# Transformer forward pass with softmax, Fourier, mLSTM and gated linear attention mixers

A Trainium2 kernel in raw Bass, and a series of changes to it. Each change is traced through the code, then its result is given.

`plan()` lays out a list of phases, and each engine's block walks that list with its own stage functions, so the four instruction streams run side by side. They are ordered only by named semaphores, most of whose thresholds `p.at` offsets by what earlier phases have raised; on the Vector engine `link` adds a wait after an instruction whose result the next one needs. Activations stay in SBUF buffers such as `resid`, `hT`, `big3`, `mixT` and `vtok`, `scr` is reused through several views, and all matmul output goes to the eight banks of `ps`. In the gated-linear-attention phase, eight streams (two directions, four heads) get their in-chunk scores masked into `amask`. `pe_odd` then sums the in-chunk term and four rounds of state products in bank `h`, while `dve_odd` updates `state` between rounds and evacuates the banks after `o_done`.

## The inputs

The reference program's inputs, by name, type and shape:

~~~text
x: float32 [1, 256, 1024]
c: float32 [1, 1024]
ctx: float32 [1, 256, 1024]
c_ctx: float32 [1024]
w_mod: float32 [2, 1024, 3072]
b_mod: float32 [2, 3072]
g_pre: float32 [2, 1024]
g_post: float32 [2, 1024]
w_in: float32 [2, 1024, 2816]
w_out: float32 [2, 1024, 1024]
sink: float32 [2, 8]
w_fourier: float32 [2, 4, 64, 64]
conv_w: float32 [2, 3, 256]
conv_b: float32 [2, 256]
c_2: float32 [1, 1024]
ctx_2: float32 [1, 256, 1024]
c_ctx_2: float32 [1024]
ada_w_2: float32 [2, 1024, 9216]
ada_b_2: float32 [2, 9216]
norm_g_2: float32 [2, 3, 1024]
ffn_w_in_2: float32 [2, 2, 1024, 5632]
ffn_w_out_2: float32 [2, 2, 2816, 1024]
even_w_in_2: float32 [1, 1024, 3088]
even_w_out_2: float32 [1, 1024, 1024]
diff_lambda_2: float32 [1, 4, 64]
diff_norm_g_2: float32 [1, 128]
mlstm_conv_w_2: float32 [1, 3, 512]
mlstm_conv_b_2: float32 [1, 512]
mlstm_gate_b_2: float32 [1, 4, 4]
mlstm_norm_g_2: float32 [1, 4, 128]
odd_w_in_2: float32 [1, 1024, 3104]
odd_w_out_2: float32 [1, 1024, 1024]
gla_w_gate_2: float32 [1, 2, 16, 512]
gla_b_gate_2: float32 [1, 2, 512]
gla_norm_g_2: float32 [1, 256]
final_g_2: float32 [1024]
~~~

## The kernel

This version passes the check below. Parts that the changes do not touch are left out, as marked.

~~~python
import math
from contextlib import ExitStack
import numpy as np
import concourse.bass as bass
from concourse import mybir
F32 = mybir.dt.float32
U32 = mybir.dt.uint32
ALU = mybir.AluOpType
ACT = mybir.ActivationFunctionType
AX = mybir.AxisListType
P = 128
D = 1024
KC = D // P
SEQ = 256
CTX = 256
NT = SEQ + CTX
TT = NT // P
DEPTH = 2
EPS = 1e-6
BANK = 512
HD = 64
HEADS = 8
Q_PER_KV = 4
PROJ1 = 2816
D_FF = 2816
FC = D_FF // P
EVEN_IN = 3088
ODD_IN = 3104
DA_HEADS = 4
ML_HEADS = 4
GLA_HEADS = 4
CHUNK = 64
LAM_INIT = 0.8 - 0.6 * math.exp(-0.3 * 0)
GLA_TAU = 16.0
RING = 4
SEG = 256
NEG = -1.0e30
def shape_constants():
    c = {}
    c["ident"] = np.eye(P, dtype=np.float32)
    freqs = HD // 4
    inv = np.power(np.float32(10000.0), -np.arange(freqs, dtype=np.float32) / np.float32(freqs)).astype(np.float32)
    t = np.arange(SEQ)
    pos = np.stack([t // 64, t % 64]).astype(np.float32)
    rope = np.zeros((P, 2, SEQ), np.float32)
    for p in range(P):
        axis, half, f = (p % 64) // 32, (p % 32) // 16, p % 16
        ang = (pos[axis] * inv[f]).astype(np.float32)
        rope[p, 0] = np.cos(ang)
        rope[p, 1] = np.sin(ang) * (-1.0 if half == 0 else 1.0)
    c["rope"] = rope.reshape(P, 2 * SEQ)
    a64 = 2 * np.pi * (np.outer(np.arange(64), np.arange(64)) % 64) / 64
    dftc = np.zeros((P, 2, P))
    for g in range(2):
        s = slice(64 * g, 64 * g + 64)
        dftc[s, 0, s] = np.cos(a64) / 8
        dftc[s, 1, s] = np.sin(a64) / 8
    c["dftc"] = dftc.reshape(P, 2 * P).astype(np.float32)
    an = 2 * np.pi * (np.outer(np.arange(SEQ), np.arange(SEQ)) % SEQ) / SEQ
    dftn = np.stack([np.cos(an), -np.sin(an)]) / 16
    c["dftn"] = dftn.reshape(2, 2, P, SEQ).transpose(2, 1, 0, 3).reshape(P, 4 * SEQ).astype(np.float32)
    q, k = np.arange(P)[:, None], np.arange(P)[None, :]
    c["wmask"] = np.stack([np.where(k <= q, 0, NEG), np.where(k >= q, 0, NEG)], 1).reshape(P, 2 * P).astype(np.float32)
    m = np.zeros((P, 2, 2, SEQ), np.float32)
    for tile in range(2):
        s = tile * P + np.arange(P)[:, None]
        tq = np.arange(SEQ)[None, :]
        m[:, 0, tile] = np.where(tq >= s, 0, NEG)
        m[:, 1, tile] = np.where(tq <= s, 0, NEG)
    c["mmask"] = m.reshape(P, 4 * SEQ)
    s, tq = np.arange(P)[:, None], np.arange(P)[None, :]
    same = s // CHUNK == tq // CHUNK
    g = np.stack([(tq >= s) & same, (tq <= s) & same], 1).astype(np.float32)
    c["gmask"] = np.repeat(g[:, :, None, :], 2, 2).reshape(P, 2 * SEQ)
    r = np.ones((P, 2, SEQ), np.float32)
    r[:, 0, 0::CHUNK] = 0
    r[:, 1, CHUNK - 1::CHUNK] = 0
    c["restart"] = r.reshape(P, 2 * SEQ)
    sel = np.zeros((P, 8, P), np.float32)
# ... lines 80 to 89 left out
CONST = shape_constants()
CONST_COLS = {}
# ... lines 92 to 95 left out
CONST_W = _at
class Phase:
    def __init__(self, kind, rises, **kw):
        self.kind, self.rises, self.kw, self.start = kind, rises, kw, {}
    def at(self, name, k=0):
        return self.start.get(name, 0) + k
def gemm_rises(n, per, banks=4):
    r = {"unit_done": n * per}
    for j in range(banks):
        r[f"bank_free{j}"] = len(range(j, n, banks))
    return r
def plan():
    ph = []
    def add(kind, rises, **kw):
        ph.append(Phase(kind, rises, **kw))
    def gemm(w, col0, n, evac, tok=(0, NT), src="hT", ks=(KC,), **kw):
        add("gemm", gemm_rises(n, len(ks)), w=w, col0=col0, n=n, evac=evac, tok=tok, src=src, ks=ks, **kw)
    def norm(mode, nt, n=0, **kw):
        add("norm", {"sq_ready": 8, "sq_used": 8, "ms_ready": 1, "rms_ready": 1, "normed": 8 * nt // SEQ,
                     "h_ready": 8 if mode == "pre" else 0}, mode=mode, nt=nt, n=n, **kw)
    def mod(block, l):
        segs = (3 if block == 0 else 9) * D // SEG
        add("mod", {"mod_rows": segs, "mod_cols": segs, "bank_free4": segs // 2, "bank_free5": segs // 2,
                    "bank_free6": segs}, block=block, l=l, segs=segs)
        add("modvec", {"mod_ready": 1}, block=block, l=l)
# ... lines 121 to 142 left out
        def ffn(i, nt):
            norm("pre", nt, block=1, l=l, n=2 * i)
            gemm(("ffn_w_in_2", l, i), 0, 2 * FC, "swiglu", tok=(0, nt))
            gemm(("ffn_w_out_2", l, i), 0, KC, "resid", tok=(0, nt), src="big", ks=(8, 8, 6), l=l, g=2 * i)
# ... lines 147 to 183 left out
def build_program(nc, t, const, out):
    phases, total = plan()
    seen = {}
    with ExitStack() as stack:
        def sb(name, shape, dt=F32):
            return stack.enter_context(nc.sbuf_tensor(name, shape, dt))
# ... lines 190 to 221 left out
        ps = stack.enter_context(nc.psum_tensor("ps", [P, 8, BANK], F32))
        sems = {}
        def S(name):
            if name not in sems:
                sems[name] = stack.enter_context(nc.semaphore(name))
            return sems[name]
        def up(ins, name, times=1):
            seen[name] = seen.get(name, 0) + times
            return ins.then_inc(S(name), 1)
        def C(name):
            a, n = CONST_COLS[name]
            return cst[:, a:a + n]
# ... lines 234 to 247 left out
        G_PRE, G_POST, NORM_G, FINAL_G = 32, 48, 64, 112
        CONV_W, CONV_B, MCONV_W, MCONV_B, DIFF_G, ML_G, GLA_G, GLA_B = 0, 12, 16, 28, 32, 33, 37, 39
        SWAP16 = [i ^ 16 for i in range(32)]
        block = stack.enter_context(nc.Block())
        def weight(key):
            w = t[key[0]]
            for i in key[1:]:
                w = w[i]
            return w
        def evacuated(eng, p):
            for b in range(8):
                if p.at(f"bank_free{b}"):
                    eng.wait_ge(S(f"bank_free{b}"), p.at(f"bank_free{b}"))
        def turns(eng, n, step):
            full = n // step
            if full > 1:
                with eng.Fori(0, full) as i:
                    yield i, range(step), full
            elif full == 1:
                yield 0, range(step), 1
            if n % step:
                yield full, range(n % step), 1
        def gemm_step(p):
            return 4
        def sp_setup(eng, p):
# ... lines 273 to 293 left out
            for g in range(2):
                for d in range(2):
                    at = 3072 + 8 * g + 4 * d
                    eng.dma_start(wgate[:, :, 64 * g + 32 * d:64 * g + 32 * d + 4], evw[:, :, at:at + 4],
                                  allow_slow_non_contiguous=True).then_inc(S("consts_in"), 16)
                    eng.dma_start(gateb[32 * d:32 * d + 4, g:g + 1], t["mlstm_gate_b_2"][8 * g + 4 * d:8 * g + 4 * d + 4, :],
                                  allow_slow_non_contiguous=True).then_inc(S("consts_in"), 16)
            odw = t["odd_w_in_2"][0].rearrange("(k p) n -> p k n", p=P)
            for d in range(2):
# ... lines 303 to 306 left out
        CONST_LOADS = 33
        def sp_load(eng, p):
            if p.kw["which"] == 0:
                for i, n in enumerate(("x", "ctx")):
                    eng.dma_start(xstage[:, 2 * i:2 * i + 2, :], t[n].rearrange("(a p) d -> p a d", p=P)).then_inc(S("tokens_in"), 16)
            else:
                eng.wait_ge(S("unit_done"), p.at("unit_done"))
                eng.dma_start(xstage[:, 2:4, :], t["ctx_2"].rearrange("(a p) d -> p a d", p=P)).then_inc(S("tokens_in"), 16)
# ... lines 315 to 340 left out
        def sp_store(eng, p):
            for tile in range(2):
                for half in range(2):
                    eng.wait_ge(S("out_sb"), 2 * tile + half + 1)
                    eng.dma_start(out[tile * P:(tile + 1) * P, half * 512:half * 512 + 512],
                                  vtok[:, tile, half * 512:half * 512 + 512]).then_inc(S("out_written"), 16)
            eng.wait_ge(S("out_written"), 64)
        mm, tr = nc.tensor.matmul, nc.tensor.transpose
        def pe_setup(eng, p):
            eng.wait_ge(S("consts_in"), 16 * CONST_LOADS)
            up(tr(ps[:, 0, 0:120], rows1[:, :], ident[0:120, 0:120]), "rows_T")
            up(tr(ps[:, 1, 0:47], rows2[:, :], ident[0:47, 0:47]), "rows_T")
# ... lines 353 to 385 left out
        def pe_norm(eng, p):
            nt = p.kw["nt"]
            evacuated(eng, p)
            for c in range(KC):
                eng.wait_ge(S("sq_ready"), p.at("sq_ready", c + 1))
                up(mm(ps[:, 7, 0:nt], onesPP, sq[:, c % 2, 0:nt], start=c == 0, stop=c == KC - 1), "sq_used")
# ... lines 392 to 417 left out
        def pe_store(eng, p):
            eng.wait_ge(S("normed"), p.at("normed"))
            for tile in range(2):
                for half in range(2):
                    for c in range(4):
                        last = tr(ps[:, 2 * tile + half, c * P:(c + 1) * P], hT[:, half * 4 + c, tile * P:(tile + 1) * P], ident)
                    up(last, "out_T")
        chain = {"dve": 0, "act": 0}
        act = nc.scalar.activation
        def alink(ins):
            chain["act"] += 1
            ins.then_inc(S("act_chain"), 1)
            nc.scalar.wait_ge(S("act_chain"), chain["act"])
        def act_setup(eng, p):
            eng.wait_ge(S("zeroed"), 6)
            eng.wait_ge(S("rows_sb"), 2)
            for blk in range(2):
                up(act(svec[:, blk, :, 0:2], cols1[:, 16 * blk:16 * blk + 16].rearrange("p (v k) -> p k v", v=2), ACT.Silu), "s_ready")
        def act_load(eng, p):
            a = 0 if p.kw["which"] == 0 else SEQ
            for c in range(1, KC, 2):
                eng.wait_ge(S("tokens_T"), p.at("tokens_T", c + 1))
                up(act(resid[:, c, a:NT], ps[:, c, a:NT], ACT.Copy), f"bank_free{c}")
        def act_norm(eng, p):
            nt, mode = p.kw["nt"], p.kw["mode"]
            src = hT if mode == "post" else resid
            evacuated(eng, p)
            eng.wait_ge(S("normed"), p.at("normed")) if p.at("normed") else None
            for c in range(KC):
                if c >= 2:
# ... lines 448 to 478 left out
        def gemm_out(k, j, n):
            if k["evac"] == "tok":
                return ps[:, j, :].rearrange("p (a n) -> p a n", n=P)
            return ps[:, j, 0:n]
        def gemm_dst(k, i, j, n):
            if k["evac"] == "tok":
                return vtok[:, :, bass.ds(i * (4 * P) + (k["dst"] + j * P), P)]
            if k["dst"] == "hT":
                return hT[:, :, :].rearrange("p c n -> p (c n)")[:, bass.ds(i * (4 * NT) + j * NT, n)]
            return big[:, bass.ds(i * (4 * NT) + (k["dst"] + j) * NT, n)]
        def act_store(eng, p):
            for g in (1, 3):
                eng.wait_ge(S("out_T"), g + 1)
                eng.wait_ge(S("out_sb"), g)
                up(act(vtok[:, g // 2, (g % 2) * 512:(g % 2) * 512 + 512], ps[:, g, :], ACT.Copy), "out_sb")
        V = nc.vector
        def link(ins):
            chain["dve"] += 1
            ins.then_inc(S("dve_chain"), 1)
            nc.vector.wait_ge(S("dve_chain"), chain["dve"])
        def dve_setup(eng, p):
# ... lines 500 to 508 left out
        def dve_load(eng, p):
            a = 0 if p.kw["which"] == 0 else SEQ
            for c in range(0, KC, 2):
                eng.wait_ge(S("tokens_T"), p.at("tokens_T", c + 1))
                up(V.tensor_copy(resid[:, c, a:NT], ps[:, c, a:NT]), f"bank_free{c}")
# ... lines 514 to 523 left out
        def dve_modvec(eng, p):
# ... lines 525 to 527 left out
            def gcol(at):
                return cols1[:, at:at + KC].unsqueeze(2).broadcast_to([P, KC, 2])
            T, A = modT[m], modA[m]
# ... lines 531 to 533 left out
            else:
                for i in range(3):
                    V.scalar_tensor_tensor(A[:, 2 * i], T[:, 24 * i + 8:24 * i + 16, :], 1.0, gcol(NORM_G + 24 * l + 8 * i), ALU.add, ALU.mult)
                    last = V.tensor_scalar(A[:, 2 * i + 1], T[:, 24 * i + 16:24 * i + 24, :], 1.0 if i == 1 else 0.5, None, ALU.mult)
            up(last, "mod_ready")
            eng.wait_ge(S("mod_ready"), p.at("mod_ready", 1))
        def dve_norm(eng, p):
# ... lines 541 to 547 left out
            for c in range(KC):
                for v in range(nt // SEQ):
                    cols = slice(v * SEQ, (v + 1) * SEQ)
                    if mode == "pre":
                        up(V.scalar_tensor_tensor(hT[:, c, cols], resid[:, c, cols], modA[m][:, 2 * p.kw["n"] if p.kw["block"] else 0, c, v:v + 1],
                                                  rstd[:, cols], ALU.mult, ALU.mult), "normed")
                    elif mode == "post":
                        link(V.scalar_tensor_tensor(hT[:, c, cols], hT[:, c, cols], modA[m][:, 1, c, v:v + 1], rstd[:, cols], ALU.mult, ALU.mult))
                        up(V.tensor_tensor(resid[:, c, cols], resid[:, c, cols], hT[:, c, cols], ALU.add), "normed")
                    else:
                        up(V.scalar_tensor_tensor(hT[:, c, cols], resid[:, c, cols], cols1[:, FINAL_G + c:FINAL_G + c + 1],
                                                  rstd[:, cols], ALU.mult, ALU.mult), "normed")
            eng.wait_ge(S("normed"), p.at("normed", 8 * (nt // SEQ)))
        def dve_gemm(eng, p):
            k = p.kw
            a, b = k["tok"]
            n = b - a
            per, u0 = len(k["ks"]), p.at("unit_done")
            for i, js, rounds in turns(eng, k["n"], gemm_step(p)):
                for j in js:
                    if k["evac"] != "resid" and (j % 2) != (k["evac"] == "swiglu"):
                        continue
                    eng.wait_ge(S("unit_done"), i * (4 * per) + (u0 + j * per + per))
                    if k["evac"] == "swiglu":
                        eng.wait_ge(S(f"bank_free{j - 1}"), p.at(f"bank_free{j - 1}") + i + 1)
                        up(V.tensor_tensor(big[:, bass.ds(i * (2 * NT) + (j // 2) * NT, n)], sg[:, j // 2, 0:n], ps[:, j, 0:n], ALU.mult),
                           f"bank_free{j}", rounds)
                    elif k["evac"] == "resid":
                        gate = modA[2 + k["l"]][:, :, :, :].rearrange("p s c v -> p (s c v)")
                        for v in range(n // SEQ):
                            cols = bass.ds(i * (4 * NT) + j * NT + v * SEQ, SEQ)
                            rs = resid[:, :, :].rearrange("p c n -> p (c n)")[:, cols]
                            at = (2 * k["g"] + 1) * KC * 2 + j * 2 + v
                            last = V.scalar_tensor_tensor(rs, ps[:, j, v * SEQ:(v + 1) * SEQ], gate[:, bass.ds(i * 8 + at, 1)], rs,
                                                          ALU.mult, ALU.add)
                        up(last, f"bank_free{j}", rounds)
                    else:
                        up(V.tensor_copy(gemm_dst(k, i, j, n), gemm_out(k, j, n)), f"bank_free{j}", rounds)
        def dve_store(eng, p):
            for g in (0, 2):
                eng.wait_ge(S("out_T"), g + 1)
                if g:
                    eng.wait_ge(S("out_sb"), g)
                up(V.tensor_copy(vtok[:, g // 2, (g % 2) * 512:(g % 2) * 512 + 512], ps[:, g, :]), "out_sb")
        probs = scr[:, 0:2048].rearrange("p (s k) -> p s k", k=512)
        probsT = scr[:, 2048:4096].rearrange("p (s b q) -> p s b q", s=2, b=4)
        dftU = scr[:, 4096:6144].rearrange("p (g k) -> p g k", k=512)
        dftF = scr[:, 6144:7168].rearrange("p (c n) -> p c n", n=NT)
        kswap = scr[:, 7168:7680]
        nmx, nm, rsum, esink = (small[:, 32 * i:32 * i + 32] for i in range(4))
        def items1(p):
            x = [(h, 0, 0, 4) for h in range(HEADS)]
            return x + ([(h, SEQ, SEQ, 2) for h in range(HEADS)] if p.kw["both"] else [])
        def pe_mix1(eng, p):
# ... lines 602 to 604 left out
            for c in range(2):
                for s in range(sets):
                    for a in range(2):
                        last = mm(ps[:, 2 * c + s, a * 256:a * 256 + 256], big3[:, 10 + c, s * SEQ + a * P:s * SEQ + a * P + P],
                                  C("dftc"), start=True, stop=True)
                    up(last, "dft1")
            eng.wait_ge(S("dft1_sb"), p.at("dft1_sb", 2 * sets))
# ... lines 612 to 690 left out
            def keep_T(i):
                h, q0, k0, kt = items[i]
                if i >= 2:
                    eng.wait_ge(S("pv_done"), p.at("pv_done", i - 1))
                for qt in range(2):
                    eng.wait_ge(S("probsT_done"), p.at("probsT_done", 2 * i + qt + 1))
                    up(act(probsT[:, i % 2, 0:kt, qt * P:qt * P + P], ps[:, 4 + qt, 0:kt * P].rearrange("p (b q) -> p b q", q=P), ACT.Copy),
                       "probsT_sb")
            for i in range(len(items)):
                exps(i)
                if i:
                    keep_T(i - 1)
            keep_T(len(items) - 1)
        def conv3(y, x, w, bias, nt, done=None):
            link(V.tensor_scalar(y[:, 0:nt], x[:, 0:nt], w(1), bias, ALU.mult, ALU.add))
            for s in range(nt // SEQ):
                a, b = s * SEQ, (s + 1) * SEQ
                link(V.scalar_tensor_tensor(y[:, a + 1:b], x[:, a:b - 1], w(0), y[:, a + 1:b], ALU.mult, ALU.add))
                ins = V.scalar_tensor_tensor(y[:, a:b - 1], x[:, a + 1:b], w(2), y[:, a:b - 1], ALU.mult, ALU.add)
                up(ins, done) if done and b == nt else link(ins)
        def rotary(chunks, n, tmp, name):
            shape = [P, n, SEQ]
            x, tmp = chunks[:, :, 0:SEQ], tmp.rearrange("p (c n) -> p c n", n=SEQ)
            link(V.stream_shuffle(tmp, x, SWAP16))
            link(V.tensor_tensor(tmp, tmp, ropeS.unsqueeze(1).broadcast_to(shape), ALU.mult))
            link(V.tensor_tensor(x, x, ropeC.unsqueeze(1).broadcast_to(shape), ALU.mult))
            up(V.tensor_tensor(x, x, tmp, ALU.add), name)
        def dve_mix1(eng, p):
            l, sets = p.kw["l"], 2 if p.kw["both"] else 1
            items, nt = items1(p), sets * SEQ
            hflat = hT[:, :, :].rearrange("p c n -> p (c n)")
            evacuated(eng, p)
            rotary(big3[:, 0:5], 5, hflat[:, 0:5 * SEQ], "roped")
            eng.wait_ge(S("roped"), p.at("roped", 1))
            V.tensor_copy(kswap[0:64, :], big3[64:128, 4, :])
            up(V.tensor_copy(kswap[64:128, :], big3[0:64, 4, :]), "k_swapped")
            for c in range(2):
                t_, y = hT[:, 4 + c, 0:nt], hT[:, 6 + c, 0:nt]
                link(V.tensor_tensor(t_, big3[:, 14 + c, 0:nt], big3[:, 18 + c, 0:nt], ALU.mult))
                conv3(y, t_, lambda tap: cols2[:, CONV_W + (l * 3 + tap) * 2 + c:CONV_W + (l * 3 + tap) * 2 + c + 1],
                      cols2[:, CONV_B + 2 * l + c:CONV_B + 2 * l + c + 1], nt)
                link(V.tensor_tensor(y, y, big3[:, 16 + c, 0:nt], ALU.mult))
            eng.wait_ge(S("gates_done"), p.at("gates_done", 1))
            up(V.tensor_tensor(mixT[:, 6:8, 0:nt], hT[:, 6:8, 0:nt], big3[:, 20:22, 0:nt], ALU.mult), "conv_done")
            for c in range(2):
                eng.wait_ge(S("dft3"), p.at("dft3", c + 1))
                up(V.tensor_tensor(mixT[:, 4 + c, 0:nt], ps[:, 6 + c, 0:nt], big3[:, 12 + c, 0:nt], ALU.mult), "dft3_gated")
            def maxima(i):
                h, q0, k0, kt = items[i]
                for qt in range(2):
                    n = 2 * i + qt
                    eng.wait_ge(S("scores_ready"), p.at("scores_ready", n + 1))
                    link(V.reduce_max(nmx[:, n:n + 1], ps[:, 2 * (i % 2) + qt, 0:kt * P], AX.X, negate=True))
                    up(V.tensor_scalar(nm[:, n:n + 1], nmx[:, n:n + 1], HD ** -0.5, nsink[:, l * HEADS + h:l * HEADS + h + 1],
                                       ALU.mult, ALU.min), "negmax_ready")
            def normalise(i):
                h, q0, k0, kt = items[i]
                for qt in range(2):
# ... lines 749 to 753 left out
                    up(V.tensor_scalar(pr, pr, nmx[:, n:n + 1], None, ALU.mult), "probs_ready")
            def gate(pair):
                h, q0, k0, kt = items[2 * pair]
                eng.wait_ge(S("pv_done"), p.at("pv_done", 2 * pair + 2))
                up(V.tensor_tensor(mixT[:, h // 2, q0:q0 + SEQ], ps[:, 6 + pair % 2, 0:SEQ], big3[:, 6 + h // 2, q0:q0 + SEQ], ALU.mult),
                   "att_gated")
# ... lines 760 to 775 left out
        def keys2(qt):
            return (0, 4) if qt < 2 else (SEQ, 2)
# ... lines 778 to 793 left out
            def transposes(i):
                kt = keys2(items2[i][1])[1]
                eng.wait_ge(S("probs_ready"), p.at("probs_ready", i + 1))
                if i >= 2:
                    eng.wait_ge(S("probsT_sb"), p.at("probsT_sb", i - 1))
                for kb in range(kt):
                    last = tr(ps[:, 4 + i % 2, kb * P:kb * P + P], probs[:, 2 * (i % 2), kb * P:kb * P + P], ident)
                up(last, "probsT_done")
# ... lines 802 to 822 left out
            def head_sums(n):
                eng.wait_ge(S("hsq"), p.at("hsq", n + 1))
                for h in range(4):
                    last = mm(ps[:, h, :], onesPP, hsq[:, h, :], start=True, stop=True)
                up(last, "hsum")
# ... lines 828 to 867 left out
        def act_even(eng, p):
# ... lines 869 to 883 left out
            def keep_T(i):
                n = keys2(items2[i][1])[1] * P
                if i >= 2:
                    eng.wait_ge(S("pv_done"), p.at("pv_done", i - 1))
                eng.wait_ge(S("probsT_done"), p.at("probsT_done", i + 1))
                up(act(wT[:, i % 2, 0:n], ps[:, 4 + i % 2, 0:n], ACT.Copy), "probsT_sb")
# ... lines 890 to 894 left out
            def head_roots(n, src, dst):
                up(act(hsq[:, :, :], src, ACT.Square), "hsq")
                eng.wait_ge(S("hms"), p.at("hms", n + 1))
                up(act(dst, dst, ACT.Sqrt), "hrms")
            eng.wait_ge(S("att_evac"), p.at("att_evac", 8))
            head_roots(0, big3[:, 20:24, :], mixT[:, 0:4, :])
            eng.wait_ge(S("conv_lin"), p.at("conv_lin", 1))
            up(act(big3[:, 16:20, :], big3[:, 16:20, :], ACT.Silu), "conv_silu")
            up(act(big3[:, 12:16, :], big3[:, 12:16, :], ACT.Sigmoid), "osig")
# ... lines 904 to 908 left out
                    def a_of(tile):
                        at = tile * 64 + 32 * d + h
                        return acol[:, at:at + 1]
# ... lines 912 to 927 left out
        def dve_even(eng, p):
            evacuated(eng, p)
            eng.wait_ge(S("gate_rows"), p.at("gate_rows", 2))
            V.tensor_scalar(grow[0], ps[0:64, 6, :], gateb[:, 0:1], None, ALU.add)
            up(V.tensor_scalar(grow[1], ps[0:64, 7, :], gateb[:, 1:2], None, ALU.add), "gate_bias")
            rotary(big3[:, 0:8], 8, mixT[:, 0:4, :].rearrange("p c n -> p (c n)"), "roped2")
            for i in range(2):
                link(V.tensor_tensor(dlam[:, 128 * i:128 * i + 64], dlam[:, 128 * i:128 * i + 64], dlam[:, 128 * i + 64:128 * i + 128], ALU.mult))
                ins = V.reduce_sum(small[:, 160 + i:161 + i], dlam[:, 128 * i:128 * i + 64], AX.X)
                link(ins) if i == 0 else up(ins, "lam_e")
            eng.wait_ge(S("lam_ready"), p.at("lam_ready", 1))
            link(V.scalar_tensor_tensor(small[:, 164:165], small[:, 163:164], -LAM_INIT, small[:, 162:163], ALU.add, ALU.subtract))
            link(V.tensor_scalar(small[:, 165:166], cols2[:, DIFF_G:DIFF_G + 1], 1.0 - LAM_INIT, None, ALU.mult))
            def maxima(i):
                kt = keys2(items2[i][1])[1]
                for c in range(2):
                    n = 2 * i + c
                    eng.wait_ge(S("scores_ready"), p.at("scores_ready", n + 1))
                    link(V.reduce_max(nmx[:, n:n + 1], ps[:, 2 * (i % 2) + c, 0:kt * P], AX.X, negate=True))
                up(V.tensor_scalar(nm[:, 2 * i:2 * i + 2], nmx[:, 2 * i:2 * i + 2], HD ** -0.5, None, ALU.mult), "negmax_ready")
            def combine(i):
                kt = keys2(items2[i][1])[1]
                n, b = 2 * i, 2 * (i % 2)
                eng.wait_ge(S("probs_raw"), p.at("probs_raw", n + 2))
                link(V.reciprocal(esink[:, n:n + 2], rsum[:, n:n + 2]))
                link(V.tensor_tensor(esink[:, n + 1:n + 2], esink[:, n + 1:n + 2], small[:, 164:165], ALU.mult))
                p0, p1 = probs[:, b, 0:kt * P], probs[:, b + 1, 0:kt * P]
                link(V.tensor_scalar(p0, p0, esink[:, n:n + 1], None, ALU.mult))
                up(V.scalar_tensor_tensor(p0, p1, esink[:, n + 1:n + 2], p0, ALU.mult, ALU.add), "probs_ready")
            def keep(g):
                eng.wait_ge(S("pv_done"), p.at("pv_done", 2 * g + 2))
                up(V.tensor_copy(big3[:, 20 + g // 2, (g % 2) * SEQ:(g % 2) * SEQ + SEQ], ps[:, 6 + g % 2, 0:SEQ]), "att_evac")
            maxima(0)
            for i in range(len(items2)):
                if i + 1 < len(items2):
                    maxima(i + 1)
                combine(i)
                if i >= 3 and i % 2:
                    keep((i - 3) // 2)
            keep(len(items2) // 2 - 1)
            for c in range(4):
                conv3(big3[:, 16 + c, :], big3[:, 8 + c, :], lambda tap: cols2[:, MCONV_W + tap * 4 + c:MCONV_W + tap * 4 + c + 1],
                      cols2[:, MCONV_B + c:MCONV_B + c + 1], NT, "conv_lin" if c == 3 else None)
            def head_norm(n, src, g, dst):
                eng.wait_ge(S("hsum"), p.at("hsum", n + 1))
                up(V.tensor_scalar(dst, ps[:, 0:4, :], 1.0 / P, EPS, ALU.mult, ALU.add), "hms")
                eng.wait_ge(S("hrms"), p.at("hrms", n + 1))
                link(V.reciprocal(dst, dst))
                for h in range(4):
                    ins = V.scalar_tensor_tensor(dst[:, h, :], src[:, h, :], g(h), dst[:, h, :], ALU.mult, ALU.mult)
                return ins
            up(head_norm(0, big3[:, 20:24, :], lambda h: small[:, 165:166], mixT[:, 0:4, :]), "mix_done")
            f, b, a, m = grow[1], grow[3], grow[0], grow[2]
            eng.wait_ge(S("gate_ln"), p.at("gate_ln", 1))
            link(V.scalar_tensor_tensor(f, f, 0.0, grow[2], ALU.min, ALU.subtract))
            def scan(dst, data, op0, op1, first):
                fw, bw = slice(0, 32), slice(32, 64)
                link(V.tensor_tensor_scan(dst[fw, SEQ:NT], first(fw, SEQ, NT), data[fw, SEQ:NT], 0.0, op0, op1))
                link(V.tensor_tensor_scan(dst[fw, 0:SEQ], first(fw, 0, SEQ), data[fw, 0:SEQ], dst[fw, NT - 1:NT], op0, op1))
                link(V.tensor_tensor_scan(dst[bw, SEQ:NT][:, ::-1], first(bw, SEQ, NT)[:, ::-1], data[bw, SEQ:NT][:, ::-1], 0.0, op0, op1))
                link(V.tensor_tensor_scan(dst[bw, 0:SEQ][:, ::-1], first(bw, 0, SEQ)[:, ::-1], data[bw, 0:SEQ][:, ::-1], dst[bw, SEQ:SEQ + 1], op0, op1))
# ... lines 989 to 1024 left out
        ckdT = scr[:, 2560:4608].rearrange("p (i n) -> p i n", n=SEQ)
        state = scr[:, 4608:6656].rearrange("p (i n) -> p i n", n=SEQ)
        amask = scr[:, 0:2048].rearrange("p (i n) -> p i n", n=SEQ)
        bend, blast, eblast = small[:, 0:8], small[:, 32:64], small[:, 64:96]
        STREAMS = [(d, h) for d in range(2) for h in range(GLA_HEADS)]
        def pe_odd(eng, p):
# ... lines 1031 to 1034 left out
            eng.wait_ge(S("lr_sb"), p.at("lr_sb", 1))
            for i, (d, h) in enumerate(STREAMS):
                if i >= 4:
                    eng.wait_ge(S("z_sb"), p.at("z_sb", i - 3))
                r = slice(32 * d, 32 * d + 16)
                up(mm(ps[:, 1 + i % 4, :], wgla[r, h * P:h * P + P], lrT[r, :], start=True, stop=True), "z_done")
            eng.wait_ge(S("z_sb"), p.at("z_sb", 8))
            for i, (d, h) in enumerate(STREAMS):
                eng.wait_ge(S("ckd"), p.at("ckd", i + 1))
                if i >= 4:
                    eng.wait_ge(S("ckd_sb"), p.at("ckd_sb", i - 3))
                for a in range(2):
                    last = tr(ps[:, i % 4, a * P:a * P + P], ckd[:, i, a * P:a * P + P], ident)
                up(last, "ckd_T")
            for i, (d, h) in enumerate(STREAMS):
                eng.wait_ge(S("ckd_sb"), p.at("ckd_sb", i + 1))
                if i >= 4:
                    eng.wait_ge(S("st_sb"), p.at("st_sb", i - 3))
                for a in range(2):
                    last = mm(ps[:, 4 + i % 4, 0:SEQ], ckdT[:, i, a * P:a * P + P], vtok[:, 2 + a, h * SEQ:h * SEQ + SEQ], start=a == 0, stop=a == 1)
                up(last, "st_done")
            for i, (d, h) in enumerate(STREAMS):
                eng.wait_ge(S("x_in"), p.at("x_in", i + 1))
                eng.wait_ge(S("xkd_sb"), p.at("xkd_sb", i - 3)) if i >= 4 else eng.wait_ge(S("ckd_sb"), p.at("ckd_sb", 8))
                for a in range(2):
                    last = tr(ps[:, i % 4, a * P:a * P + P], hT[:, i, a * P:a * P + P], ident)
                up(last, "xkd_T")
                eng.wait_ge(S("a_sb"), p.at("a_sb", i - 3)) if i >= 4 else eng.wait_ge(S("st_sb"), p.at("st_sb", 8))
                for a in range(2):
                    last = mm(ps[:, 4 + i % 4, a * P:a * P + P], mixT[:, i, SEQ + a * P:SEQ + a * P + P], mixT[:, i, a * P:a * P + P],
                              start=True, stop=True)
                up(last, "a_done")
            eng.wait_ge(S("xkd_sb"), p.at("xkd_sb", 8))
            eng.wait_ge(S("a_sb"), p.at("a_sb", 8))
            for i, (d, h) in enumerate(STREAMS):
                for half in range(2):
                    for a in range(2):
                        mm(ps[:, h, half * SEQ + a * P:half * SEQ + a * P + P], vtok[:, a, h * SEQ + half * P:h * SEQ + half * P + P],
                           amask[:, i, a * P:a * P + P], start=d + half + a == 0, stop=False, skip_group_check=True)
            for st in range(4):
                for i, (d, h) in enumerate(STREAMS):
                    c = 3 - st if d else st
                    r, a, n = slice(64 * (c % 2), 64 * (c % 2) + 64), c // 2, 8 * st + i
                    if st:
                        eng.wait_ge(S("u_sb"), p.at("u_sb", n - 7))
                    for half in range(2):
                        last = mm(ps[:, h, half * SEQ + c * CHUNK:half * SEQ + c * CHUNK + CHUNK], state[:, i, half * P:half * P + P],
                                  mixT[:, i, c * CHUNK:c * CHUNK + CHUNK], start=False, stop=True, skip_group_check=True)
                    if st < 3:
                        if n >= 4:
                            eng.wait_ge(S("u_sb"), p.at("u_sb", n - 3))
                        up(mm(ps[:, 4 + n % 4, 0:SEQ], hT[r, i, SEQ + a * P:SEQ + a * P + P], vtok[r, a, h * SEQ:h * SEQ + SEQ],
                              start=True, stop=True), "u_done")
            up(last, "o_done")
            for h in range(GLA_HEADS):
                eng.wait_ge(S("hsq"), p.at("hsq", h + 1))
                for half in range(2):
                    last = mm(ps[:, 4 + h, 0:SEQ], onesPP, hT[:, h, half * SEQ:half * SEQ + SEQ], start=half == 0, stop=half == 1)
                up(last, "hsum")
            eng.wait_ge(S("mix_done"), p.at("mix_done", 4))
        def act_odd(eng, p):
            evacuated(eng, p)
            eng.wait_ge(S("lr_done"), p.at("lr_done", 1))
            up(act(lrT, ps[0:64, 0, :], ACT.Copy), "lr_sb")
            up(act(big3[:, 8:16, 0:SEQ], big3[:, 8:16, 0:SEQ], ACT.Silu), "r_silu")
            for d in range(2):
# ... lines 1101 to 1111 left out
            for i in range(8):
                b = big3[:, 16 + i, 0:SEQ]
                act(mixT[:, i, 0:SEQ], b, ACT.Exp, scale=1.0 / GLA_TAU)
                act(mixT[:, i, SEQ:NT], b, ACT.Exp, scale=-1.0 / GLA_TAU)
                for c in range(4):
                    cols = slice(c * CHUNK, (c + 1) * CHUNK)
                    act(hT[:, i, cols], b[:, cols], ACT.Exp, bias=blast[:, 4 * i + c:4 * i + c + 1], scale=-1.0 / GLA_TAU)
                up(act(eblast[:, 4 * i:4 * i + 4], blast[:, 4 * i:4 * i + 4], ACT.Exp), "x_exp")
            for i in range(8):
                eng.wait_ge(S("xkd_T"), p.at("xkd_T", i + 1))
                up(act(hT[:, i, SEQ:NT], ps[:, i % 4, 0:SEQ], ACT.Copy), "xkd_sb")
            for h in range(GLA_HEADS):
                eng.wait_ge(S("o_sb"), p.at("o_sb", h + 1))
                up(act(hT[:, h, :], big3[:, 4 + h, :], ACT.Square), "hsq")
            for h in range(GLA_HEADS):
                eng.wait_ge(S("hms"), p.at("hms", h + 1))
                up(act(hT[:, 4 + h, 0:SEQ], hT[:, 4 + h, 0:SEQ], ACT.Sqrt), "hrms")
        def dve_odd(eng, p):
            evacuated(eng, p)
            for i in range(8):
                eng.wait_ge(S("z_done"), p.at("z_done", i + 1))
                up(V.tensor_scalar(big3[:, 16 + i, :], ps[:, 1 + i % 4, :], cols2[:, GLA_B + i:GLA_B + i + 1], None, ALU.add), "z_sb")
            for d in range(2):
                eng.wait_ge(S("la_ln"), p.at("la_ln", d + 1))
                z, e = big3[:, 16 + 4 * d:20 + 4 * d, :], hT[:, 4 * d:4 * d + 4, :]
                link(V.scalar_tensor_tensor(z, z, 0.0, e, ALU.min, ALU.subtract))
                for h in range(GLA_HEADS):
                    i = 4 * d + h
                    back = slice(None, None, -1) if d else slice(None)
                    bc, bx = big3[:, 16 + i, SEQ:NT], big3[:, 16 + i, 0:SEQ]
                    V.tensor_tensor_scan(bc[:, back], ones[:, 0:SEQ], bc[:, back], 0.0, ALU.mult, ALU.add)
                    link(V.tensor_tensor_scan(bx[:, back], restart[:, d, :][:, back], bx[:, back], 0.0, ALU.mult, ALU.add))
                    end = bc[:, 0:1] if d else bc[:, SEQ - 1:SEQ]
                    ends = bx.rearrange("p (c k) -> p c k", k=CHUNK)[:, :, 0 if d else CHUNK - 1]
                    V.tensor_scalar(blast[:, 4 * i:4 * i + 4], ends, 1.0 / GLA_TAU, None, ALU.mult)
                    up(V.tensor_scalar(bend[:, i:i + 1], end, 1.0 / GLA_TAU, None, ALU.mult), "cums")
            for i, (d, h) in enumerate(STREAMS):
                eng.wait_ge(S("c_exp"), p.at("c_exp", i + 1))
                up(V.tensor_tensor(ckd[:, i, :], ckd[:, i, :], big3[:, 4 + h, SEQ:NT], ALU.mult), "ckd")
            for i in range(8):
                eng.wait_ge(S("st_done"), p.at("st_done", i + 1))
                up(V.tensor_copy(state[:, i, :], ps[:, 4 + i % 4, 0:SEQ]), "st_sb")
            link(V.memset(amask[:, :, :], 0.0))
            for i, (d, h) in enumerate(STREAMS):
                eng.wait_ge(S("x_exp"), p.at("x_exp", i + 1))
                V.scalar_tensor_tensor(mixT[:, i, 0:SEQ], big3[:, h, 0:SEQ], P ** -0.5, mixT[:, i, 0:SEQ], ALU.mult, ALU.mult)
                V.tensor_tensor(mixT[:, i, SEQ:NT], big3[:, 4 + h, 0:SEQ], mixT[:, i, SEQ:NT], ALU.mult)
                up(V.tensor_tensor(hT[:, i, 0:SEQ], big3[:, 4 + h, 0:SEQ], hT[:, i, 0:SEQ], ALU.mult), "x_in")
            for i, (d, h) in enumerate(STREAMS):
                eng.wait_ge(S("a_done"), p.at("a_done", i + 1))
                up(V.copy_predicated(amask[:, i, :], gmask[:, d, :].bitcast(U32), ps[:, 4 + i % 4, 0:SEQ]), "a_sb")
            for st in range(3):
                for i, (d, h) in enumerate(STREAMS):
                    c, n = 3 - st if d else st, 8 * st + i
                    eng.wait_ge(S("u_done"), p.at("u_done", n + 1))
                    up(V.scalar_tensor_tensor(state[:, i, :], state[:, i, :], eblast[:, 4 * i + c:4 * i + c + 1], ps[:, 4 + n % 4, 0:SEQ],
                                              ALU.mult, ALU.add), "u_sb")
            eng.wait_ge(S("o_done"), p.at("o_done", 1))
            for h in range(GLA_HEADS):
                up(V.tensor_copy(big3[:, 4 + h, :], ps[:, h, :]), "o_sb")
            for h in range(GLA_HEADS):
                eng.wait_ge(S("hsum"), p.at("hsum", h + 1))
                up(V.tensor_scalar(hT[:, 4 + h, 0:SEQ], ps[:, 4 + h, 0:SEQ], 1.0 / (2 * P), EPS, ALU.mult, ALU.add), "hms")
            eng.wait_ge(S("r_silu"), p.at("r_silu", 1))
            for h in range(GLA_HEADS):
                eng.wait_ge(S("hrms"), p.at("hrms", h + 1))
                rs = hT[:, 4 + h, 0:SEQ]
                link(V.reciprocal(rs, rs))
                for half in range(2):
                    o = mixT[:, 2 * h + half, 0:SEQ]
                    link(V.scalar_tensor_tensor(o, big3[:, 4 + h, half * SEQ:half * SEQ + SEQ], cols2[:, GLA_G + half:GLA_G + half + 1], rs,
                                                ALU.mult, ALU.mult))
                    last = V.tensor_tensor(o, o, big3[:, 8 + 2 * h + half, 0:SEQ], ALU.mult)
                up(last, "mix_done")
        def run(eng, stages):
            for p in phases:
                if p.kind in stages:
                    stages[p.kind](eng, p)
        @block.sync
        def _(eng):
            run(eng, {"setup": sp_setup, "load": sp_load, "mod": sp_mod, "gemm": sp_gemm, "store": sp_store})
        @block.tensor
        def _(eng):
            run(eng, {"setup": pe_setup, "load": pe_load, "mod": pe_mod, "norm": pe_norm, "gemm": pe_gemm,
                      "mix1": pe_mix1, "even": pe_even, "odd": pe_odd, "store": pe_store})
        @block.scalar
        def _(eng):
            run(eng, {"setup": act_setup, "load": act_load, "norm": act_norm, "gemm": act_gemm,
                      "mix1": act_mix1, "even": act_even, "odd": act_odd, "store": act_store})
        @block.vector
        def _(eng):
            run(eng, {"setup": dve_setup, "load": dve_load, "mod": dve_mod, "modvec": dve_modvec, "norm": dve_norm,
                      "gemm": dve_gemm, "mix1": dve_mix1, "even": dve_even, "odd": dve_odd, "store": dve_store})
    for name, n in total.items():
        assert seen.get(name, 0) == n, (name, seen.get(name, 0), n)
INPUTS = ["x", "c", "ctx", "c_ctx", "w_mod", "b_mod", "g_pre", "g_post", "w_in", "w_out", "sink", "w_fourier", "conv_w",
# ... lines 1208 to 1232 left out
def kernel(**inputs):
# ... lines 1234 to 1237 left out
    for name in INPUTS:
        a = np.ascontiguousarray(inputs[name])
        arrays[f"in_{name}"] = a
        aps[name] = nc.dram_tensor(f"in_{name}", a.shape, mybir.dt.from_np(a.dtype), kind="ExternalInput").ap()
    arrays["in_const"] = np.ascontiguousarray(np.concatenate(list(CONST.values()), axis=1))
    const = nc.dram_tensor("in_const", (P, CONST_W), F32, kind="ExternalInput").ap()
    out = nc.dram_tensor("out_0", (1, SEQ, D), F32, kind="ExternalOutput").ap()
# ... lines 1245 to 1248 left out
~~~

## The check

Each version is built for the chip and then run in the instruction-level simulator with its race detector on. The run must end, and the outputs must be finite and agree with the reference within bounds. A version can fail by a data race (a PSUM bank conflict among them), a semaphore race, a deadlock, NaN or inf, wrong values, a read of memory that it has not written, or a refusal by the build. The simulator fills memory that was never written with NaN and refuses most reads of bytes that still belong to an earlier tile.

## Change 1, to the kernel above

~~~diff
--- before.py
+++ after.py
@@ -1060,9 +1060,10 @@
                     last = tr(ps[:, i % 4, a * P:a * P + P], hT[:, i, a * P:a * P + P], ident)
                 up(last, "xkd_T")
                 eng.wait_ge(S("a_sb"), p.at("a_sb", i - 3)) if i >= 4 else eng.wait_ge(S("st_sb"), p.at("st_sb", 8))
-                for a in range(2):
-                    last = mm(ps[:, 4 + i % 4, a * P:a * P + P], mixT[:, i, SEQ + a * P:SEQ + a * P + P], mixT[:, i, a * P:a * P + P],
-                              start=True, stop=True)
+                for c in range(4):
+                    r = slice(64 * (c % 2), 64 * (c % 2) + 64)
+                    last = mm(ps[r, 4 + i % 4, (c // 2) * CHUNK:(c // 2) * CHUNK + CHUNK], mixT[:, i, SEQ + c * CHUNK:SEQ + c * CHUNK + CHUNK],
+                              mixT[:, i, c * CHUNK:c * CHUNK + CHUNK], start=True, stop=True)
                 up(last, "a_done")
             eng.wait_ge(S("xkd_sb"), p.at("xkd_sb", 8))
             eng.wait_ge(S("a_sb"), p.at("a_sb", 8))
~~~

The change replaces the two 128-column score matmuls per stream in `pe_odd` with four 64-by-64 chunk matmuls into columns 0 to 127 of bank `4 + i % 4`. Two things are to be checked: whether the four `start=True` matmuls leave one another's results in that bank intact, and whether `copy_predicated` in `dve_odd` finds each chunk's block at the positions that `gmask` selects for `amask`.

Each of the four matmuls contracts 128 partitions and writes 64 rows. `c` of 0 and 2 share partitions 0 to 63, `c` of 1 and 3 share 64 to 127, and within each pair the columns are 0 to 63 and 64 to 127. The PSUM page of the Trainium skill states that `first_mm` clears written bits over the bank and the written quadrants, never data. All four only overwrite, so the blocks stay intact.

`gmask` repeats a 128-column pattern twice. On rows `r` it selects chunk 0 at columns 0 to 63, chunk 1 at 64 to 127, chunk 2 at 128 to 191 and chunk 3 at 192 to 255. The bank holds chunk 1 at columns 0 to 63, where its rows are masked out, and chunk 3 where chunk 1 belongs. Columns 128 to 255 were last written by the `st_done` matmuls, so `copy_predicated` takes state products as scores for chunks 2 and 3. The `vtok` matmuls then give wrong sums for tokens 64 to 255.

Verdict: it gives wrong values.

Result: the version gave wrong values.

~~~text
output 0 (1, 256, 1024): relative error 1.265e-01 (under 2e-2 is asked for); farthest at (0, 107, 260): -1.9165399074554443 for -0.41601794958114624
~~~

## Change 2, to the kernel above

~~~diff
--- before.py
+++ after.py
@@ -49,6 +49,7 @@
         rope[p, 0] = np.cos(ang)
         rope[p, 1] = np.sin(ang) * (-1.0 if half == 0 else 1.0)
     c["rope"] = rope.reshape(P, 2 * SEQ)
+    a64 = 2 * np.pi * np.outer(np.arange(64), np.arange(64)) % (2 * np.pi * 64) / 64
     a64 = 2 * np.pi * (np.outer(np.arange(64), np.arange(64)) % 64) / 64
     dftc = np.zeros((P, 2, P))
     for g in range(2):
@@ -573,7 +574,8 @@
                         up(V.tensor_tensor(big[:, bass.ds(i * (2 * NT) + (j // 2) * NT, n)], sg[:, j // 2, 0:n], ps[:, j, 0:n], ALU.mult),
                            f"bank_free{j}", rounds)
                     elif k["evac"] == "resid":
-                        gate = modA[2 + k["l"]][:, :, :, :].rearrange("p s c v -> p (s c v)")
+                        gate = modA[2 + k["l"]][:, 2 * k["g"] + 1].rearrange("p c v -> p (c v)") if False else \
+                            modA[2 + k["l"]][:, :, :, :].rearrange("p s c v -> p (s c v)")
                         for v in range(n // SEQ):
                             cols = bass.ds(i * (4 * NT) + j * NT + v * SEQ, SEQ)
                             rs = resid[:, :, :].rearrange("p c n -> p (c n)")[:, cols]
@@ -1060,17 +1062,13 @@
                     last = tr(ps[:, i % 4, a * P:a * P + P], hT[:, i, a * P:a * P + P], ident)
                 up(last, "xkd_T")
                 eng.wait_ge(S("a_sb"), p.at("a_sb", i - 3)) if i >= 4 else eng.wait_ge(S("st_sb"), p.at("st_sb", 8))
-                for a in range(2):
-                    last = mm(ps[:, 4 + i % 4, a * P:a * P + P], mixT[:, i, SEQ + a * P:SEQ + a * P + P], mixT[:, i, a * P:a * P + P],
-                              start=True, stop=True)
+                for c in range(4):
+                    r = slice(64 * (c % 2), 64 * (c % 2) + 64)
+                    last = mm(ps[r, 4 + i % 4, (c // 2) * CHUNK:(c // 2) * CHUNK + CHUNK], mixT[:, i, SEQ + c * CHUNK:SEQ + c * CHUNK + CHUNK],
+                              mixT[:, i, c * CHUNK:c * CHUNK + CHUNK], start=True, stop=True)
                 up(last, "a_done")
             eng.wait_ge(S("xkd_sb"), p.at("xkd_sb", 8))
             eng.wait_ge(S("a_sb"), p.at("a_sb", 8))
-            for i, (d, h) in enumerate(STREAMS):
-                for half in range(2):
-                    for a in range(2):
-                        mm(ps[:, h, half * SEQ + a * P:half * SEQ + a * P + P], vtok[:, a, h * SEQ + half * P:h * SEQ + half * P + P],
-                           amask[:, i, a * P:a * P + P], start=d + half + a == 0, stop=False, skip_group_check=True)
             for st in range(4):
                 for i, (d, h) in enumerate(STREAMS):
                     c = 3 - st if d else st
~~~

The change adds an overwritten `a64` assignment and a constant conditional around `gate`, computes `pe_odd` scores as four 64-by-64 blocks, and removes the matmuls of `vtok` with `amask`. Two things are to be checked: whether the first matmul into each `ps[:, h, :]` overwrites what the bank held before, and whether the intra-chunk term still reaches the output that `o_done` announces.

The removed loop held the only `start` that could be true for these sums, `start=d + half + a == 0`; every `state` matmul has `start=False`. Before them, banks 0 to 3 took the `xkd_T` transposes, last for streams 4 to 7, whose `a` of 1 wrote columns 128 to 255 on all partitions. The PSUM page of the Trainium skill says that an fp32 transpose sets the written bits of its columns, and that a matmul without `first_mm` adds where the bit is set. For chunks 2 and 3 with `half` 0, state products are therefore added onto transposed keys.

`copy_predicated` still fills `amask`, now from blocks at other columns, but the loop that multiplied `vtok` by it is gone. The misplaced blocks reach no sum, and the intra-chunk term is absent when `o_done` rises. `dve_odd` copies both errors into `big3`.

The added `a64` is overwritten by the next line and `if False` keeps the old `gate`, so neither matters. Wrong values reach the output.

Verdict: it gives wrong values.

Result: the version gave wrong values.

~~~text
output 0 (1, 256, 1024): relative error 1.213e-01 (under 2e-2 is asked for); farthest at (0, 230, 383): 0.9742758870124817 for 2.392664670944214
~~~

## Change 3, to the kernel above

This one passes the check and is taken as given; later changes start from it.

~~~diff
--- before.py
+++ after.py
@@ -49,6 +49,7 @@
         rope[p, 0] = np.cos(ang)
         rope[p, 1] = np.sin(ang) * (-1.0 if half == 0 else 1.0)
     c["rope"] = rope.reshape(P, 2 * SEQ)
+    a64 = 2 * np.pi * np.outer(np.arange(64), np.arange(64)) % (2 * np.pi * 64) / 64
     a64 = 2 * np.pi * (np.outer(np.arange(64), np.arange(64)) % 64) / 64
     dftc = np.zeros((P, 2, P))
     for g in range(2):
@@ -573,7 +574,8 @@
                         up(V.tensor_tensor(big[:, bass.ds(i * (2 * NT) + (j // 2) * NT, n)], sg[:, j // 2, 0:n], ps[:, j, 0:n], ALU.mult),
                            f"bank_free{j}", rounds)
                     elif k["evac"] == "resid":
-                        gate = modA[2 + k["l"]][:, :, :, :].rearrange("p s c v -> p (s c v)")
+                        gate = modA[2 + k["l"]][:, 2 * k["g"] + 1].rearrange("p c v -> p (c v)") if False else \
+                            modA[2 + k["l"]][:, :, :, :].rearrange("p s c v -> p (s c v)")
                         for v in range(n // SEQ):
                             cols = bass.ds(i * (4 * NT) + j * NT + v * SEQ, SEQ)
                             rs = resid[:, :, :].rearrange("p c n -> p (c n)")[:, cols]
~~~

## Change 4, on top of change 3

~~~diff
--- before.py
+++ after.py
@@ -1080,8 +1080,11 @@
                     if st:
                         eng.wait_ge(S("u_sb"), p.at("u_sb", n - 7))
                     for half in range(2):
-                        last = mm(ps[:, h, half * SEQ + c * CHUNK:half * SEQ + c * CHUNK + CHUNK], state[:, i, half * P:half * P + P],
-                                  mixT[:, i, c * CHUNK:c * CHUNK + CHUNK], start=False, stop=True, skip_group_check=True)
+                        o = ps[:, h, half * SEQ + c * CHUNK:half * SEQ + c * CHUNK + CHUNK]
+                        mm(o, vtok[r, a, h * SEQ + half * P:h * SEQ + half * P + P], amask[r, i, a * CHUNK:a * CHUNK + CHUNK],
+                           start=n == h and half == 0, stop=False, skip_group_check=True)
+                        last = mm(o, state[:, i, half * P:half * P + P], mixT[:, i, c * CHUNK:c * CHUNK + CHUNK],
+                                  start=False, stop=True, skip_group_check=True)
                     if st < 3:
                         if n >= 4:
                             eng.wait_ge(S("u_sb"), p.at("u_sb", n - 3))
~~~

The change adds, before each `state` matmul in `pe_odd`, a 64-row matmul of `vtok` with a 64-column slice of `amask`, the first per bank with `start` set. Two things are to be checked: whether `amask[r, i, a * CHUNK:a * CHUNK + CHUNK]` holds chunk `c`'s scores as `dve_odd` lays them out, and whether `ps[:, h, :]` ends with each intra-chunk term counted exactly once.

`copy_predicated` fills `amask[:, i, :]` where `gmask` is set: chunk `c` lies on rows `r` from column 64 times `c`, and the rest is zero. The slice starts at 64 times `c // 2`, so chunk 0 is found, chunks 1 and 2 read zeros, and chunk 3 reads chunk 1's block.

The earlier loop's products are still computed, but `start` at `n == h` clears the bank's written bits, so the next matmul in each column overwrites them. Only the slices that the new matmuls read count. Those sums are wrong, yet a race is met during the run, before outputs are compared.

The new matmuls contract 64 partitions, which makes them row tiles. At `n` 0, `vtok` starts at partition 0; at `n` 4, `c` is 3 and it starts at partition 64. Both write all 128 partitions of bank 0. `if st:` is false, and the `u_sb` wait of `n` 4 stands after its matmuls, so no wait separates them. The Trainium skill's PSUM page leaves synchronising row tiles on one bank to software.

Verdict: it fails with a data race.

Result: the version failed with a data race.

~~~text
PsumBankConflict: PSUM bank conflict (core 0): PE WRITE(ps) and the earlier PE WRITE(ps) both use PSUM bank 0, partitions 0-31, and nothing orders them: the earlier instruction is PE instruction #4753 and engine PE is only synchronized with PE instructions through #4718. PSUM collision: two Tensor Engine matmuls from different row tiles (stationary operands at SBUF partitions 0 and 64, tiling mode 64x128) write the same PSUM bank quadrant (partitions 0-127 and 0-127) without ordering. The PE array runs different row tiles of one tiling mode concurrently; on trn2 this is NRT error 1004 (PSUM_COLLISION) at 4 or more fp32 columns per matmul and silently wrong sums at 1-2 columns. Order the two with a semaphore wait, or put them on different banks. (neuron-cc's scheduler fences such pairs, in a pass concourse does not run; Tile serializes the accesses to each PSUM bank.)
[cut]
~~~
